# A change to a kernel

A Trainium2 kernel in raw Bass. Each change is traced through the code before it is run; then its result is given, and at the end why.

## The inputs

From the reference program:

~~~python
D_MODEL = 1024
BATCH = 1
SEQ = 128
DEPTH = 2
DEC_BATCH = 1
DEC_SEQ = 256
PAST_LEN = 128
GRID_W = 64
MOD_CHUNKS = 6
EPS = 1e-6
POOL_WIDTH = D_MODEL // 2
POOL_GROUPS = 4
POOL_GROUP_W = POOL_WIDTH // POOL_GROUPS
POOL_WINDOWS = (2, 4, 8, 16)
N_Q_HEADS = 8
N_KV_HEADS = 2
GQA_GROUP = N_Q_HEADS // N_KV_HEADS
HEAD_DIM = 64
ATTN_WIDTH = N_Q_HEADS * HEAD_DIM
KV_WIDTH = N_KV_HEADS * HEAD_DIM
WINDOW = 128
BLOCK = 128
ROPE_BASE = 10000.0
ATTN_SCALE = HEAD_DIM ** -0.5
SSD_HEADS = 16
SSD_HEADDIM = 64
SSD_INNER = SSD_HEADS * SSD_HEADDIM
SSD_GROUPS = 2
HEADS_PER_GROUP = SSD_HEADS // SSD_GROUPS
D_STATE = 128
CONV_W = 5
CHUNK = 128
CONV_CH = SSD_INNER + 2 * SSD_GROUPS * D_STATE
N_BRANCH = 3
D_FF = 4 * D_MODEL
IN_SIZES = (POOL_WIDTH, ATTN_WIDTH, KV_WIDTH, KV_WIDTH, SSD_INNER, CONV_CH, 2 * SSD_HEADS, N_BRANCH * D_MODEL)
IN_COLS = sum(IN_SIZES)
kernel_name = "hybrid_pool_swa_ssd_prefix_dit_step"
~~~

The reference program's inputs, by name, type and shape:

~~~text
x_prompt: float32 [1, 128, 1024]
x_sample: float32 [1, 256, 1024]
cache_k: float32 [1, 2, 128, 2, 64]
cache_v: float32 [1, 2, 128, 2, 64]
state_ssd: float32 [1, 2, 2, 16, 64, 128]
c: float32 [1, 1024]
c_ctx: float32 [1024]
w_mod: float32 [2, 1024, 6144]
b_mod: float32 [2, 6144]
norm1_g: float32 [2, 1024]
norm2_g: float32 [2, 1024]
w_in: float32 [2, 1024, 6944]
pool_w: float32 [2, 4, 128, 128]
pool_scale: float32 [2, 512]
w_pool_o: float32 [2, 512, 1024]
q_norm_g: float32 [2, 64]
k_norm_g: float32 [2, 64]
attn_sink: float32 [2, 8]
w_attn_o: float32 [2, 512, 1024]
conv_w: float32 [2, 5, 1536]
conv_b: float32 [2, 1536]
dt_bias: float32 [2, 2, 16]
a_log: float32 [2, 2, 16]
d_skip: float32 [2, 16]
ssd_norm_g: float32 [2, 1024]
w_ssd_o: float32 [2, 1024, 1024]
w_out: float32 [2, 1024, 1024]
w_mlp1: float32 [2, 1024, 4096]
w_mlp2: float32 [2, 4096, 1024]
~~~

## The kernel

This version passes the check below. Parts that the changes do not touch are left out, as marked.

~~~python
from contextlib import ExitStack
import numpy as np
import concourse.bass as bass
from concourse import mybir
F32 = mybir.dt.float32
F32R = mybir.dt.float32r
ALU = mybir.AluOpType
ACT = mybir.ActivationFunctionType
AX_X = mybir.AxisListType.X
P = 128
D = 1024
KT = D // P
DEPTH = 2
CTX = 128
LAT = 256
T = CTX + LAT
TT = T // P
EPS = 1e-6
HD = 64
NQ, NKV = 8, 2
NQK = NQ + NKV
# ... lines 22 to 25 left out
SH = 16
HG = 8
# ... lines 28 to 38 left out
PPW = 8 + CTX + 8 + LAT + 8
SEG = ((0, CTX), (CTX, T))
# ... lines 41 to 47 stand in the diff
    def run(l, name, n, first=0):
        return [(l, name, i) for i in range(first, first + n)]
# ... lines 50 to 55 left out
        fill = [u for name, n in POOL_FILL for u in run(l, name, n)]
# ... lines 57 to 118 left out
GATES = {"gpa": 0, "gpb": 1, "gaa": 2, "gab": 3, "gsa": 4, "gsb": 5}
GATED = {"poa": 0, "pob": 1, "aoa": 2, "aob": 3, "so": 4}
# ... lines 121 to 127 stand in the diff
def constants():
    out = np.zeros((P, CONST_COLS), np.float32)
    r = np.arange(P)
    def put(name, value):
        a, b = CONST[name]
        out[:value.shape[0], a:b] = value.reshape(value.shape[0], -1)
# ... lines 134 to 141 left out
    rope = np.zeros((P, 2, 2, HD), np.float32)
    for t in range(2):
        pos = t * P + r
        for half, at in enumerate((pos // GRID_W, pos % GRID_W)):
# ... lines 146 to 150 left out
    edge = np.zeros((P, 4, 2, 8), np.float32)
    for g, w in enumerate(WINDOWS):
        for i in range(8):
            edge[:, g, 0, i] = w / (min(i + w // 2, CTX) - max(i - w // 2, 0))
            at = CTX - 8 + i
# ... lines 156 to 161 stand in the diff
                  norm2_g, w_in, pool_w, pool_scale, w_pool_o, q_norm_g, k_norm_g, attn_sink, w_attn_o, conv_w,
                  conv_b, dt_bias, a_log, d_skip, ssd_norm_g, w_ssd_o, w_out, w_mlp1, w_mlp2,
                  y_prompt, y_sample, new_k, new_v, new_state):
    def rows(w):
# ... lines 166 to 184 left out
    with ExitStack() as ctx:
        def sb(name, shape, dt=F32):
            return ctx.enter_context(nc.sbuf_tensor(name, shape, dt))
# ... lines 188 to 190 left out
        def sem(name):
            return ctx.enter_context(nc.semaphore(name))
        slots = [sb_two_types(f"raw{i}", f"wlo{i}", [P, 1024]) for i in range(RAW)]
        raw, wlo = [r[:] for r, _ in slots], [w[:] for _, w in slots]
        whi = sb("whi", [P, WS, 1024], F32R)
        xT = sb("xT", [P, KT, T])
        def rows_of(name):
# ... lines 198 to 205 stand in the diff
        arena_g = sb("arena_g", [P, 4 * T + KT * T])
        arena_s = sb("arena_s", [P, 7680])
# ... lines 208 to 216 stand in the diff
        rows_b = sb("rows_b", [48, P])
        pcols = sb("pcol", [P, DEPTH, 148])
        pw = sb("pw", [P, 4, P])
        bcast = sb("bcast", [P, 216])
        kvc = sb("kvc", [P, 2, P])
        modcs = sb("modc", [P, DEPTH, 48, 2])
        coefs = sb("coef", [P, DEPTH, 2, KT, 2])
# ... lines 224 to 233 stand in the diff
        y_ps = ctx.enter_context(nc.psum_tensor("y_ps", [P, 2, 512], F32))
        aux = y_ps[:, 1, :]
        ybank = y_ps[:, 0, :]
        def const(name):
            a, b = CONST[name]
            return cst[:, a:b]
        ident, upper, lower, ones = const("ident"), const("upper"), const("lower"), const("ones")
# ... lines 241 to 246 stand in the diff
        modrow = arena_s[:, 4096 + 4 * PPW:4096 + 4 * PPW + 512]
        gate = [arena_g[:, k * T:(k + 1) * T] for k in range(4)]
        merged = arena_g[:, 4 * T:].rearrange("p (k t) -> p k t", k=KT)
# ... lines 250 to 252 left out
        ew = arena_s[:, 0:2048].rearrange("p (b h i) -> p b h i", b=2, h=HG)
# ... lines 254 to 262 left out
        pu = arena_s[:, 4096:4096 + 4 * PPW].rearrange("p (g t) -> p g t", g=4)
# ... lines 264 to 269 stand in the diff
            return (pcol[:, 0:60].rearrange("p (w j) -> p w j", w=CONV_W), pcol[:, 60:72], pcol[:, 72:80], pcol[:, 80:88],
# ... lines 271 to 273 left out
        (dtr, dtv, dta, dte, dtw, dtl, dtm, dtd, dtf, adt, acs, eac, etot, wdec) = [dts[:, i] for i in range(14)]
# ... lines 275 to 283 left out
        tri_ready, ctrans, csil_ready, c4_ready = (sem("tri_ready"), sem("ctrans"), sem("csil_ready"),
# ... lines 285 to 294 left out
        scores_ready, nbias_ready, probs_exp, sexp_ready, probs_ready = (sem("scores_ready"), sem("nbias_ready"),
                                                            sem("probs_exp"), sem("sexp_ready"), sem("probs_ready"))
# ... lines 297 to 299 left out
        cpad_ready, conv_ready, silu_ready, xtm_done, xtm_ready = (sem("cpad_ready"), sem("conv_ready"),
# ... lines 301 to 306 stand in the diff
        aux_done, aux_free = sem("aux_done"), sem("aux_free")
        cbm_ready, dtxd_ready, dtx_ready, xd_ready = sem("cbm_ready"), sem("dtxd_ready"), sem("dtx_ready"), sem("xd_ready")
        st_ready, stT_ready = sem("st_ready"), sem("stT_ready")
        seg_done, exp_ready, w_ready, ydiag_done, y_free = (sem("seg_done"), sem("exp_ready"), sem("w_ready"),
                                                            sem("ydiag_done"), sem("y_free"))
        state_loaded, state_staged, state_out = sem("state_loaded"), sem("state_staged"), sem("state_out")
        zs_ready, yz_ready, ysq_ready, yn_ready, ytrans, ssd_hi, ssd_ready = (sem("zs_ready"), sem("yz_ready"),
# ... lines 314 to 353 left out
        def tm_cols(i):
            return slice(i * P, (i + 1) * P)
        CV = ((0, P), (CTX + 2, CTX + 2 + P), (CTX + 2 + P, CVW))
        @block.sync
        def _(sp):
# ... lines 359 to 370 left out
            def wide(l, name, i, w, k0, c0):
                issue(l, name, i, w[k0:k0 + 256, c0:c0 + 512], 512)
# ... lines 373 to 495 left out
        def _(pe):
            pe.wait_ge(const_loaded, 48)
            nc.tensor.transpose(aux[:, 0:16], crow, ident[0:16, 0:16]).then_inc(ctrans, 1)
            pe.wait_ge(x_loaded, 32)
            for k in range(KT):
                if k >= 4:
                    pe.wait_ge(x_mlp, k - 3)
                for t in range(TT):
                    last = nc.tensor.transpose(bank[k % 4][:, tm_cols(t)], xbuf[:, t, tm_cols(k)], ident)
                last.then_inc(xtrans, 1)
# ... lines 506 to 512 stand in the diff
                    if before is not None:
                        signal, value = freed(before)
# ... lines 515 to 627 left out
                def scores(i):
# ... lines 629 to 632 left out
                    for h in range(2):
                        part = slice(64 * h, 64 * h + 64)
# ... lines 635 to 661 left out
                def pool_mix(g):
                    pe.wait_ge(pooled_ready, l * 4 + g + 1)
                    dst = claim((l, "pmix", g))
                    nc.tensor.matmul(dst[:, 0:CTX], pw[:, g, :], pu[:, g, 8:8 + CTX], start=True, stop=True,
                                     skip_group_check=True)
                    nc.tensor.matmul(dst[:, CTX:T], pw[:, g, :], pu[:, g, 16 + CTX:16 + T], start=True,
                                     stop=True, skip_group_check=True).then_inc(pmix_done, 1)
                fillers = [(name, i) for name, n in POOL_FILL + SSD_FILL for i in range(n)]
                filled = [0]
                def fill(n=1):
                    for _ in range(n):
                        name, i = fillers[filled[0]]
                        filled[0] += 1
                        if name in GATES:
                            gemm_cm(name, i, ahi, alo, 4 * (i % 2), i % 2 == 0, i % 2 == 1)
                            continue
                        if name == "poa" and i == 0:
                            pe.wait_ge(pmix_ready, l * 4 + 4)
                        if name == "aoa" and i == 0:
                            pe.wait_ge(attn_ready, l * 12 + 12)
                        gemm_cm(name, i, bhi, blo, 4 if name[0] == "a" else 0, True, True)
# ... lines 683 to 694 left out
                    pv(i)
                if l == 0:
# ... lines 697 to 702 stand in the diff
                        nc.tensor.matmul(aux[:, at:at + 16], tri[e], adt[:, at:at + 16], start=True, stop=True,
                                         skip_group_check=True)
                ins = nc.tensor.matmul(aux[:, 96:192], ones, adt, start=True, stop=True, skip_group_check=True)
                ins.then_inc(cum_done, 1)
                pe.wait_ge(decay_ready, l + 1)
# ... lines 708 to 731 stand in the diff
                    if e == 0:
# ... lines 733 to 739 left out
                for g in range(2):
# ... lines 741 to 750 left out
                    def yoff(n, t, e, s):
                        single(g, n)
                        a, b = CV[t]
                        nc.tensor.matmul(aux, bc_cm[:, 2 + g, a:b], st[:, s, :], start=True, stop=True).then_inc(aux_done, 1)
                    slot = SSD_SLOTS[g]
                    single(g, 0)
                    for t, (a, b) in enumerate(CV):
# ... lines 758 to 792 stand in the diff
                    fill(slot[9])
                    yoff(10, 1, 1, 3)
                    fill(slot[10])
# ... lines 796 to 802 left out
                    gemm_tm("z", i, 512)
                for i in range(4):
                    gemm_cm("gsb", i, ahi, alo, 4 * (i % 2), i % 2 == 0, i % 2 == 1)
                pe.wait_ge(yn_ready, l * TT + TT)
                pe.wait_ge(exp_ready, (l + 1) * 12)
                pe.wait_ge(aux_free, (l + 1) * 26)
                spare = (seg_ps[:, 0, :], seg_ps[:, 1, :], ybank, aux)
                for k in range(KT):
                    if k >= 4:
                        pe.wait_ge(ssd_ready, l * KT + k - 3)
                    for t in range(TT):
# ... lines 814 to 856 left out
            for k in range(KT):
                if k >= 4:
                    pe.wait_ge(out_staged, k - 3)
                for t in range(TT):
                    ins = nc.tensor.transpose(bank[k % 4][:, tm_cols(t)], xT[:, k, tm_cols(t)], ident)
                ins.then_inc(ytm_done, 1)
# ... lines 863 to 870 stand in the diff
            nc.scalar.activation(csil[:].rearrange("p v k -> p (v k)"), aux[:, 0:16], ACT.Silu).then_inc(csil_ready, 1)
# ... lines 872 to 876 left out
            def weights_to(end):
                while split[0] < end:
# ... lines 879 to 886 left out
                    nc.scalar.copy(dst, src).then_inc(hi_ready, 1)
                    split[0] += 1
            for l in range(DEPTH):
# ... lines 890 to 892 left out
                def done(name, i, m=None, of=l):
                    act.wait_ge(gemm_step, step_end(of, name, i, m))
                def squares(of, norm, k):
# ... lines 896 to 901 left out
                    nc.scalar.activation(tb[:, k % 2, 0:T], xT[:, k, :], ACT.Square).then_inc(sq_ready, 1)
# ... lines 903 to 939 left out
                for t in range(TT):
# ... lines 941 to 943 left out
                    nc.scalar.copy(val[:, t, :], src[:, 128:256]).then_inc(qkv_ready, 1)
                    nc.scalar.copy(dtr[:, t * 32:t * 32 + 32], src[:, 256:KVD_COLS]).then_inc(kvd_ready, 1)
                ahead("q", 3)
                for t in range(TT):
                    done("q", 3, t)
                    nc.scalar.copy(qk[:, t, 0:512], bank[BANKS[l, "q", t][0]][:]).then_inc(qkv_ready, 1)
                def conv_in(b):
                    ahead("xbc", 2 * b + 1)
                    for m in range(2):
# ... lines 953 to 958 left out
                        nc.scalar.copy(cpad[:, j % 2, 4 + CTX:4 + T], src[:, CTX:T]).then_inc(cpad_ready, 1)
                def conv_out(b):
                    for j in (2 * b, 2 * b + 1):
                        act.wait_ge(conv_ready, l * 12 + j + 1)
                        dst = tb[:, 2 + j % 2, 0:CVW] if j < 8 else bc_cm[:, j - 8, :]
                        nc.scalar.activation(dst, tb[:, 2 + j % 2, 0:CVW], ACT.Silu).then_inc(silu_ready, 1)
                def x_copies(b):
                    for j in (2 * b, 2 * b + 1):
# ... lines 967 to 969 left out
                        nc.scalar.copy(dst, src).then_inc(xtm_ready, 1)
                act.wait_ge(pads_zeroed, (l + 1) * 6)
                for b in range(6):
# ... lines 973 to 976 left out
                    if b == 0:
                        act.wait_ge(qkss_ready, l + 1)
                        nc.scalar.activation(rsq, ssq, ACT.Sqrt, bias=eps, scale=1.0 / HD).then_inc(qkroot_ready, 1)
                for b in range(2):
                    ahead("pool", 2 * b + 1)
                    for m in range(2):
                        done("pool", 2 * b + 1, m)
                        g = 2 * b + m
# ... lines 985 to 997 stand in the diff
                    nc.scalar.copy(kdup[:, n, :].rearrange("p (h a d) -> p h a d", h=2, a=2),
                                          src.rearrange("p (h d) -> p h d", h=2).unsqueeze(2).to_broadcast([P, 2, 2, 64]))\
                        .then_inc(kdup_ready, 1)
                for t in range(TT):
                    act.wait_ge(qkT_done, l * 5 + t + 1)
                    nc.scalar.copy(qT[:, :, tm_cols(t)], qkT_at[t].rearrange("p (h t) -> p h t", h=4)).then_inc(qkT_ready, 1)
                for kv in range(2):
                    act.wait_ge(qkT_done, l * 5 + 4 + kv)
                    nc.scalar.copy(kT[:, kv, :], qkT_at[3 + kv]).then_inc(qkT_ready, 1)
                def prob_exp(i):
# ... lines 1008 to 1012 left out
                    for h in range(2):
                        nc.scalar.activation(prob[:, h, 0:n], seg_ps[:, h, 0:n], ACT.Exp, bias=nbias[:, h:h + 1], scale=SCALE,
                                             accum_out=den[:, h:h + 1]).then_inc(probs_exp, 1)
                    act.wait_ge(sadd_ready, l * 12 + i + 1)
                    nc.scalar.activation(sexp, sadd, ACT.Exp).then_inc(sexp_ready, 1)
                def attn_round(i):
                    t, hp = i // 4, i % 4
                    act.wait_ge(pv_done, l * 12 + i + 1)
                    nc.scalar.copy(bhi[4 + hp][:, tm_cols(t)], ybank[:, 384:512]).then_inc(attn_hi, 1)
                def pool_round(g):
                    act.wait_ge(pmix_done, l * 4 + g + 1)
                    src = bank[BANKS[l, "pmix", g][0]]
                    nc.scalar.activation(bhi[g][:, :], src[:, 0:T], ACT.Copy, scale=pscol[:, g:g + 1]).then_inc(pmix_hi, 1)
# ... lines 1026 to 1045 left out
                def fill(n=1):
                    for _ in range(n):
                        name, i = filler[filled[0]]
                        filled[0] += 1
                        ahead(name, i)
                        if name in GATES and i % 2 == 1:
                            gate_rows(name, i)
                prob_exp(0)
                for i in range(12):
# ... lines 1055 to 1057 left out
                    nc.scalar.copy(probT[:, :, 0:n * P], y_ps[:, :, 0:n * P]).then_inc(pT_ready, 1)
                    if i < 11:
                        prob_exp(i + 1)
                    if 4 <= i < 8:
                        pool_round(i - 4)
# ... lines 1063 to 1068 stand in the diff
                nc.scalar.activation(etot, aux[:, 96:192], ACT.Exp).then_inc(acs_ready, 1)
                act.wait_ge(rem_ready, l + 1)
                nc.scalar.activation(wdec, dtm, ACT.Exp).then_inc(decay_ready, 1)
                def seg_exp(g, i):
                    act.wait_ge(seg_done, (l * 2 + g) * 6 + i + 1)
                    if i >= 2 or g:
                        act.wait_ge(ydiag_done, (l * 2 + g) * 6 + i - 1)
                    nc.scalar.activation(ew[:, i % 2].rearrange("p h i -> p (h i)"), seg_ps[:].rearrange("p b n -> p (b n)"),
                                         ACT.Exp).then_inc(exp_ready, 1)
                def evac(g, n, dst, signal):
                    act.wait_ge(aux_done, (l * 2 + g) * 13 + n + 1)
                    nc.scalar.copy(dst, aux).then_inc(signal, 1)
                    return signal
                for g in range(2):
                    def keep(n, dst, signal, value):
                        evac(g, n, dst, signal)
# ... lines 1085 to 1092 stand in the diff
                    keep(2, st[:, 1, :], st_ready, (l * 2 + g) * 2 + 2)
                    seg_exp(g, 2)
                    fill(slot[2])
# ... lines 1096 to 1118 left out
                for t in range(TT):
                    if t == 2:
                        act.wait_ge(ysq_ready, l * TT + 1)
# ... lines 1122 to 1125 left out
                act.wait_ge(ysq_ready, (l + 1) * TT)
                nc.scalar.activation(yrs, ysum, ACT.Sqrt, bias=eps, scale=1.0 / INNER).then_inc(yroot_ready, 1)
# ... lines 1128 to 1130 left out
                for k in range(KT):
                    act.wait_ge(ytrans, l * KT + k + 1)
                    spare = (seg_ps[:, 0, :], seg_ps[:, 1, :], ybank, aux)[k % 4]
                    nc.scalar.activation(ahi[k][:, :], spare[:, 0:T], ACT.Copy, scale=ssdcol[:, k:k + 1]).then_inc(ssd_hi, 1)
# ... lines 1135 to 1174 left out
        def _(dve):
# ... lines 1176 to 1180 left out
            def link(ins):
                linked[0] += 1
                ins.then_inc(dve_link, 1)
                dve.wait_ge(dve_link, linked[0])
# ... lines 1185 to 1194 left out
            for l in range(DEPTH):
# ... lines 1196 to 1199 left out
                def done(name, i, m=None):
                    dve.wait_ge(gemm_step, step_end(l, name, i, m))
# ... lines 1202 to 1256 left out
                def conv(b):
                    ahead("xbc", 2 * b + 1)
                    for j in (2 * b, 2 * b + 1):
# ... lines 1260 to 1266 left out
                        for w in range(1, CONV_W):
                            ins = nc.vector.scalar_tensor_tensor(row, src[:, w:w + CVW], convw[:, w, j:j + 1], row, ALU.mult, ALU.add)
# ... lines 1269 to 1271 left out
                def qk_norm():
                    dve.wait_ge(qksq_ready, l + 1)
                    heads = [P, TT, NQK, HD]
                    nc.vector.tensor_reduce(ssq, rtmp.rearrange("p t (h d) -> p t h d", d=HD), AX_X, ALU.add).then_inc(qkss_ready, 1)
# ... lines 1276 to 1281 left out
                    for t in range(TT):
                        nc.vector.tensor_tensor(qkh[:, t, 0:8], qkh[:, t, 0:8], qg.unsqueeze(1).to_broadcast([P, 8, HD]), ALU.mult)
                        ins = nc.vector.tensor_tensor(qkh[:, t, 8:10], qkh[:, t, 8:10], kg.unsqueeze(1).to_broadcast([P, 2, HD]),
# ... lines 1285 to 1287 left out
                def qk_rope():
                    qkh = qk.rearrange("p t (h d) -> p t h d", d=HD)
                    rt = rtmp.rearrange("p t (h d) -> p t h d", d=HD)
                    for t in (1, 2):
                        link(nc.vector.tensor_tensor(rt[:, 0], qkh[:, t], rope[:, t - 1, 0:1, :].to_broadcast([P, NQK, HD]), ALU.mult))
                        dve.wait_ge(qkrot_half, l * 4 + 2 * t)
                        ins = nc.vector.tensor_tensor(qkh[:, t], rt[:, 0], rt[:, t], ALU.add)
                        if t == 1:
                            link(ins)
                    ins.then_inc(qkrot_ready, 1)
                def softplus():
# ... lines 1299 to 1324 stand in the diff
                qk_rope()
# ... lines 1326 to 1330 left out
                def head_max(i):
# ... lines 1332 to 1338 left out
                    nc.vector.tensor_tensor(sadd, nbias, sink[:, 2 * hp:2 * hp + 2], ALU.add).then_inc(sadd_ready, 1)
# ... lines 1340 to 1347 left out
                def attn_rest(i):
                    t, hp = i // 4, i % 4
                    dve.wait_ge(attn_hi, l * 12 + i + 1)
                    nc.vector.tensor_tensor(blo[4 + hp][:, tm_cols(t)], ybank[:, 384:512], bhi[4 + hp][:, tm_cols(t)].bitcast(F32),
                                            ALU.subtract).then_inc(attn_ready, 1)
                def pooled(g):
                    dve.wait_ge(pwin_ready, l * 4 + g + 1)
                    a, b = 8, 16 + T
                    nc.vector.scalar_tensor_tensor(pu[:, g, a:b], pwin[:, g % 2, a:b], 1.0 / WINDOWS[g], pu[:, g, a:b],
                                                   ALU.mult, ALU.subtract).then_inc(pooled_ready, 1)
                def pool_rest(g):
                    dve.wait_ge(pmix_hi, l * 4 + g + 1)
                    nc.vector.scalar_tensor_tensor(blo[g][:, :], bank[BANKS[l, "pmix", g][0]][:, 0:T], pscol[:, g:g + 1],
                                                   bhi[g][:, :].bitcast(F32), ALU.mult, ALU.subtract).then_inc(pmix_ready, 1)
# ... lines 1362 to 1367 left out
                def fill(n=1):
                    for _ in range(n):
                        name, i = filler[filled[0]]
                        filled[0] += 1
                        ahead(name, i)
                        if name not in GATED:
                            continue
                        half, attn = name[2] == "b", name[0] == "a"
                        for m in range(2):
                            k = 4 * half + 2 * i + m
                            at = 8 * attn + k
                            done(name, i, m)
                            gated(k, at, (l, name, 2 * i + m), mtmp if attn else merged[:, k, :], gate[k % 4] if attn else merged[:, k, :])
                            if attn:
                                dve.wait_ge(gated_ready, l * 24 + at + 1)
                                link(nc.vector.tensor_tensor(merged[:, k, :], merged[:, k, :], mtmp, ALU.add))
# ... lines 1384 to 1386 left out
                for i in range(12):
# ... lines 1388 to 1395 left out
                    if i >= 8:
# ... lines 1397 to 1402 stand in the diff
                nc.vector.tensor_tensor(wdec, wdec, dta, ALU.mult).then_inc(wdec_ready, 1)
# ... lines 1404 to 1410 stand in the diff
                    return values[:, a:a + 8].unsqueeze(2).to_broadcast([P, HG, HD])
                def heads(rows):
                    return rows.rearrange("p (h d) -> p h d", d=HD)
                def next_state(g, n, t, e, src, dst):
# ... lines 1415 to 1417 left out
                    nc.vector.tensor_tensor(st[:, dst, :], st[:, dst, :], aux, ALU.add).then_inc(aux_free, 1)
                def y_diag(g, t):
# ... lines 1420 to 1422 left out
                    nc.vector.tensor_tensor(xbuf[:, t, cols], xbuf[:, t, cols], ybank, ALU.add).then_inc(y_free, 1)
                    dve.wait_ge(y_free, (l * 2 + g) * 3 + t + 1)
                def y_off(g, n, t, e):
                    cols = slice(g * 512, g * 512 + 512)
                    dve.wait_ge(aux_done, (l * 2 + g) * 13 + n + 1)
                    nc.vector.tensor_tensor(heads(ytmp), heads(aux), per_head(eac, t, e, g), ALU.mult).then_inc(aux_free, 1)
                    dve.wait_ge(aux_free, (l * 2 + g) * 13 + n + 1)
                    link(nc.vector.tensor_tensor(xbuf[:, t, cols], xbuf[:, t, cols], ytmp, ALU.add))
                for g in range(2):
# ... lines 1432 to 1442 stand in the diff
                    fill(slot[2])
                    next_state(g, 3, 2, 1, 1, 3)
                    fill(slot[3])
# ... lines 1446 to 1474 left out
                for t in range(TT):
                    nc.vector.tensor_scalar(xbuf[:, t, :], xbuf[:, t, :], yrs[:, t:t + 1], None, ALU.mult).then_inc(yn_ready, 1)
                ahead("gsb", 3)
                for k in range(KT):
                    dve.wait_ge(ssd_hi, l * KT + k + 1)
                    spare = (seg_ps[:, 0, :], seg_ps[:, 1, :], ybank, aux)[k % 4]
                    nc.vector.scalar_tensor_tensor(alo[k][:, :], spare[:, 0:T], ssdcol[:, k:k + 1], ahi[k][:, :].bitcast(F32),
                                                   ALU.mult, ALU.subtract).then_inc(ssd_ready, 1)
# ... lines 1483 to 1493 left out
                def add_to_x(k, gain, psum, signal):
                    for v, (a, b) in enumerate(SEG):
                        ins = nc.vector.scalar_tensor_tensor(xT[:, k, a:b], psum[:, a:b], modc[:, gain + k, v:v + 1], xT[:, k, a:b],
# ... lines 1497 to 1505 left out
                for q in range(4):
                    for b in range(4):
                        ahead("mlp", 16 * q + 2 * b + 1)
                        for m in range(2):
# ... lines 1510 to 1516 left out
                            nc.vector.tensor_tensor(blo[k][:, :], row, bhi[k][:, :].bitcast(F32), ALU.subtract).then_inc(hid_ready, 1)
# ... lines 1518 to 1526 left out
        def _(pool):
            pool_links = [0]
            def link(ins):
                pool_links[0] += 1
                ins.then_inc(pool_link, 1)
                pool.wait_ge(pool_link, pool_links[0])
            for l in range(DEPTH):
                pool.wait_ge(qkv_ready, (l + 1) * 6)
                nc.gpsimd.tensor_tensor(rtmp, qk, qk, ALU.mult).then_inc(qksq_ready, 1)
                pool.wait_ge(qkn_ready, l + 1)
                for t in (1, 2):
# ... lines 1538 to 1540 left out
                    for j in range(2):
                        half = s[:, :, j, :].unsqueeze(1).to_broadcast([P, NQK, 2, 16])
# ... lines 1543 to 1545 left out
                for g in range(4):
# ... lines 1547 to 1557 left out
                    s = pwin[:, g % 2, :]
                    for a, b in ((8, 8 + CTX), (16 + CTX, 16 + T)):
# ... lines 1560 to 1565 stand in the diff
                    return nc.gpsimd.tensor_tensor(dst.rearrange("p (h d) -> p h d", d=HD),
                                                   xbuf[:, t, g * 512:g * 512 + 512].rearrange("p (h d) -> p h d", d=HD),
                                                   values[:, a:a + 8].unsqueeze(2).to_broadcast([P, HG, HD]), ALU.mult)
                def dtx_rows(g, t):
# ... lines 1570 to 1572 left out
                    weighted(dtx[:, 1, :], dta, g, t, 1).then_inc(dtx_ready, 1)
                def skip_rows(g, t):
                    pool.wait_ge(dtx_ready, (l * 2 + g) * 3 + t + 1)
                    pool.wait_ge(dtxd_ready, (l * 2 + g) * 4 + 4)
                    rows = xbuf[:, t, g * 512:g * 512 + 512].rearrange("p (h d) -> p h d", d=HD)
                    nc.gpsimd.tensor_tensor(rows, rows, dskip[:, g * 8:g * 8 + 8].unsqueeze(2).to_broadcast([P, HG, HD]), ALU.mult)\
                        .then_inc(xd_ready, 1)
                for g in range(2):
                    def to_end(buf, t, e, n):
# ... lines 1582 to 1595 stand in the diff
        "w_in", "pool_w", "pool_scale", "w_pool_o", "q_norm_g", "k_norm_g", "attn_sink", "w_attn_o", "conv_w", "conv_b",
# ... lines 1597 to 1613 left out
~~~

## The check

Each version is built for the chip and then run in the instruction-level simulator with its race detector on. The run must end, and the outputs must be finite and agree with the reference within bounds. A version can fail by a data race, a semaphore race, a deadlock, NaN or inf, wrong values, a read of memory that it has not written, or a refusal by the build. The simulator fills memory that was never written with NaN and refuses most reads of bytes that still belong to an earlier tile. The race detector takes semaphore waits and drains, with what follows from them, as order. Queue order serves between TensorE's matmuls and transposes, except in the row-tile case below; on another engine it does not order a compute instruction's write after an earlier compute instruction's read, whatever the distance. It also counts as data races, when nothing orders them, two engines on one PSUM bank and 32-partition quadrant, reads included; two matmuls from different row tiles of one tiling mode into one bank and quadrant; and two Pool instructions in which different Q7 cores both read or both write the same 16 partitions, the cores being counted from each operand's start partition. A wait on an engine's compute instruction covers its earlier compute instructions. Most reads of SBUF or PSUM bytes last written under another tensor's name are refused, padding included.

## Change 1, to the kernel above

~~~diff
--- before.py
+++ after.py
@@ -41,7 +41,7 @@
 STEPS_OF = {"mod1": 1, "mod2": 1, "kvd": 3, "q": 3, "z": 3}
 POOL_FILL = (("gpa", 4), ("gpb", 4), ("poa", 2), ("pob", 2))
 SSD_FILL = (("gaa", 4), ("aoa", 2), ("gab", 4), ("aob", 2), ("gsa", 4))
-SSD_SLOTS = ((1, 1, 1, 1, 0, 1, 1, 1, 1, 0, 0, 0, 0), (1, 1, 1, 1, 0, 1, 1, 1, 1, 0, 0, 0, 0))
+SSD_SLOTS = ((2, 1, 1, 1, 0, 1, 1, 1, 0, 0, 0, 0, 0), (1, 1, 1, 1, 0, 1, 1, 1, 1, 0, 0, 0, 0))
 MOD_LATE = 10
 MOD_AT = {16 * q + j: 7 * q + j // 2 for q in range(4) for j in range(1, 15, 2)}
 def unit_order():
@@ -121,7 +121,7 @@
 CONST = {}
 _c = 0
 for _name, _n in (("ident", P), ("upper", P), ("lower", P), ("ones", P), ("mask1", P), ("mask2", P),
-                  ("rope", 2 * 2 * HD), ("edge", 4 * 16), ("comb", 16), ("eps", 1)):
+                  ("rope", 2 * 2 * HD), ("edge", 4 * 16), ("comb", 16), ("eps", 1), ("slot", 10)):
     CONST[_name] = (_c, _c + _n)
     _c += _n
 CONST_COLS = _c
@@ -156,6 +156,9 @@
             edge[:, g, 1, i] = w / (min(at + w // 2, CTX) - max(at - w // 2, 0))
     put("edge", edge)
     put("eps", np.full((P, 1), EPS, np.float32))
+    kinds = np.zeros((6, 8), np.float32)
+    kinds[:, 0:4] = ((1, -1, -1, 1), (0, 1, 0, -1), (0, 0, 1, 1), (1, 1, 0, 0), (1, 1, 0, 0), (0, 0, 1, 1))
+    put("slot", np.concatenate([kinds[:, r % 32 // 4].T, (r[:, None] % 4 == np.arange(4)[None, :]).astype(np.float32)], 1))
     put("comb", np.tile(np.kron(np.eye(8), [[1, 0], [0, 1], [1, 0], [0, 1]]), (4, 1)).astype(np.float32))
     return out
 def backbone_step(nc, consts, x_prompt, x_sample, cache_k, cache_v, state_ssd, c, c_ctx, w_mod, b_mod, norm1_g,
@@ -198,8 +201,8 @@
             t = sb(name, [P, KT, T], F32R)
             return [t[:, k, :] for k in range(KT)]
         ahi, alo = rows_of("ahi"), rows_of("alo")
-        bhi = rows_of("bhi")
-        blo = [sb(f"blo{k}", [P, T], F32R)[:] for k in range(4)]
+        bhi_all, blo_low = sb("bhi", [P, KT, T], F32R), sb("blo", [P, 4, T], F32R)
+        bhi, blo = [bhi_all[:, k, :] for k in range(KT)], [blo_low[:, k, :] for k in range(4)]
         gate2_blo = [sb_two_types(f"gate2_{k}", f"blo{k}", [P, T]) for k in range(4, 8)]
         gate2 = [g[:] for g, _ in gate2_blo]
         blo += [lo[:] for _, lo in gate2_blo]
@@ -208,9 +211,8 @@
         xbuf = sb("xbuf", [P, TT, INNER])
         bc_cm = sb("bc_cm", [P, 4, CVW])
         b_tm = sb("b_tm", [P, TT, 2 * P])
-        cbs = sb("cbs", [P, TT, P])
+        cbs = sb("cbs", [P, 2, TT, P])
         cst = sb("cst", [P, CONST_COLS])
-        tri_r = sb("tri_r", [P, 2, P], F32R)
         mask_r = sb("mask_r", [P, 3, P], F32R)
         tb = sb("tb", [P, 4, 392])
         rows_a = sb("rows_a", [100, P])
@@ -224,10 +226,6 @@
         csil = sb("csil", [P, 2, KT])
         c4 = sb("c4", [P, KT * 60])
         dts = sb("dts", [P, 14, TT * 2 * SH])
-        adt_hi = sb("adt_hi", [P, TT * 2 * SH], F32R)
-        adt_lo = sb("adt_lo", [P, TT * 2 * SH], F32R)
-        nadt_hi = sb("nadt_hi", [P, TT * 2 * SH], F32R)
-        nadt_lo = sb("nadt_lo", [P, TT * 2 * SH], F32R)
         small = sb("small", [P, 112])
         bank = [ctx.enter_context(nc.psum_tensor(f"bank{i}", [P, 512], F32)) for i in range(4)]
         seg_ps = ctx.enter_context(nc.psum_tensor("seg_ps", [P, 2, 512], F32))
@@ -241,6 +239,8 @@
         rope = const("rope").rearrange("p (t s d) -> p t s d", t=2, s=2)
         edge = const("edge").rearrange("p (g e i) -> p g e i", g=4, e=2)
         comb, eps = const("comb"), const("eps")
+        hi_part, full_part, keep_row, unit_row, keep_col, unit_col = (const("slot")[:, i:i + 1] for i in range(6))
+        own_head = const("slot")[:, 6:10]
         tri = (upper, lower)
         qkT_at = (seg_ps[:, 0, :], seg_ps[:, 1, :], ybank, aux, seg_ps[:, 0, :])
         crow = arena_s[0:16, 0:P]
@@ -264,6 +264,12 @@
         pwin = arena_s[:, 4096 + 4 * PPW:4096 + 6 * PPW].rearrange("p (g t) -> p g t", g=2)
         cpad = arena_s[:, 6544:6544 + 2 * CPW].rearrange("p (j t) -> p j t", j=2)
         mtmp = tb[:, 2, 0:T]
+        acs_hi = bhi_all[:, 2:4, :].rearrange("p k t -> p (k t)")
+        acs_col = bhi_all[:, 2:4, :].rearrange("p k t -> p (k t)").rearrange("p (i n) -> p i n", n=P)
+        acs_row = bhi_all[:, 0:2, :].rearrange("p k t -> p (k t)")
+        adt_slots = tb[:].rearrange("p a b -> p (a b)")[:, 0:6 * P]
+        acs_part = tb[:].rearrange("p a b -> p (a b)")[:, 784:784 + 6 * P]
+        spread = blo_low[:].rearrange("p k t -> p (k t)")[:, 0:8 * P].rearrange("p (b h i) -> p b h i", b=2, h=4)
         ytmp = tb[:].rearrange("p a b -> p (a b)")[:, 0:512]
         def columns(l):
             pcol = pcols[:, l, :]
@@ -301,6 +307,8 @@
                                                    sem("silu_ready"), sem("xtm_done"), sem("xtm_ready"))
         pu_ready, pooled_ready, pmix_done, pmix_hi, pmix_ready = (sem("pu_ready"), sem("pooled_ready"),
                                                    sem("pmix_done"), sem("pmix_hi"), sem("pmix_ready"))
+        acsT_done, acsT_ready, rows_ready, spread_ready = (sem("acsT_done"), sem("acsT_ready"), sem("rows_ready"),
+                                                           sem("spread_ready"))
         dt_step, dt_act, adt_ready, cum_done, acs_ready, rem_ready, decay_ready, wdec_ready = (
             sem("dt_step"), sem("dt_act"), sem("adt_ready"), sem("cum_done"), sem("acs_ready"), sem("rem_ready"),
             sem("decay_ready"), sem("wdec_ready"))
@@ -506,7 +514,7 @@
             pe.wait_ge(x_mlp, KT)
             pe.wait_ge(csil_ready, 1)
             pe.wait_ge(c4_ready, 2)
-            pe.wait_ge(tri_ready, 4)
+            pe.wait_ge(tri_ready, 3)
             for l in range(DEPTH):
                 def claim(tile):
                     b, before = BANKS[tile]
@@ -697,6 +705,11 @@
                     mod_columns(0, 1)
                 pe.wait_ge(modc_ready, l * 2 + 2)
                 pe.wait_ge(adt_ready, l + 1)
+                pe.wait_ge(probs_exp, l * 24 + 24)
+                for i in range(6):
+                    ins = nc.tensor.matmul(seg_ps[:, i // 4, tm_cols(i % 4)], adt_slots[:, tm_cols(i)], tri[i % 2], start=True, stop=True,
+                                           skip_group_check=True)
+                ins.then_inc(acsT_done, 1)
                 for t in range(TT):
                     for e in range(2):
                         at = t * 32 + e * 16
@@ -708,24 +721,14 @@
                 def single(g, n):
                     if n or g:
                         pe.wait_ge(aux_free, (l * 2 + g) * 13 + n)
-                def seg(g, i, t, e):
+                def seg(g, i):
                     if i or g:
                         pe.wait_ge(exp_ready, (l * 2 + g) * 6 + i)
-                    if i == 0 and g == 0:
-                        pe.wait_ge(probs_exp, l * 24 + 24)
-                    m = tri_r[:, e, :]
+                    pe.wait_ge(spread_ready, (l * 2 + g) * 6 + i + 1)
                     for half in range(2):
-                        a = t * 32 + e * 16 + g * 8 + half * 4
-                        dst = seg_ps[:, half, :].rearrange("p (h i) -> p h i", h=4)
-                        nc.tensor.matmul(dst, mask_r[:, 0, :], mask_r[:, 2 - e, :].unsqueeze(1).to_broadcast([P, 4, P]),
-                                         start=True, stop=False, skip_group_check=True)
-                        for part in (nadt_hi, nadt_lo):
-                            nc.tensor.matmul(dst, m, part[:, a:a + 4].unsqueeze(2).to_broadcast([P, 4, P]), start=False,
-                                             stop=False, skip_group_check=True)
-                        for h in range(4):
-                            for n, part in enumerate((adt_hi, adt_lo)):
-                                ins = nc.tensor.matmul(dst[:, h], part[:, a + h:a + h + 1].to_broadcast([P, P]), m,
-                                                       start=False, stop=h == 3 and n == 1, skip_group_check=True)
+                        part = slice(64 * g + 32 * half, 64 * g + 32 * half + 32)
+                        ins = nc.tensor.matmul(seg_ps[:, half, :], acs_row[part, tm_cols(i)],
+                                               spread[part, i % 2].rearrange("p h i -> p (h i)"), start=True, stop=True)
                     ins.then_inc(seg_done, 1)
                 def ydiag(g, t, e):
                     pe.wait_ge(w_ready, (l * 2 + g) * 6 + 2 * t + e + 1)
@@ -758,35 +761,35 @@
                         ins = nc.tensor.matmul(aux[:, tm_cols(t)], bc_cm[:, g, a:b], bc_cm[:, 2 + g, a:b], start=True, stop=True,
                                                skip_group_check=True)
                     ins.then_inc(aux_done, 1)
-                    seg(g, 0, 0, 0)
                     fill(slot[0])
+                    seg(g, 0)
                     pe.wait_ge(state_loaded, (l * 2 + g + 1) * 32)
                     transposes4(1, stage[:, 1])
-                    seg(g, 1, 0, 1)
+                    seg(g, 1)
                     fill(slot[1])
                     transposes4(2, stage[:, 2])
                     ydiag(g, 0, 0)
-                    seg(g, 2, 1, 0)
+                    seg(g, 2)
                     fill(slot[2])
                     ydiag(g, 0, 1)
                     state_sum(3, 2)
                     fill(slot[3])
                     state_sum(4, 1)
-                    seg(g, 3, 1, 1)
+                    seg(g, 3)
                     fill(slot[4])
                     state_sum(5, 0)
                     ydiag(g, 1, 0)
                     fill(slot[5])
                     pe.wait_ge(stT_ready, (l * 2 + g) * 2 + 1)
                     transposes4(6, stage[:, 0])
-                    seg(g, 4, 2, 0)
+                    seg(g, 4)
                     fill(slot[6])
                     ydiag(g, 1, 1)
                     state_sum(7, 0)
                     fill(slot[7])
                     pe.wait_ge(stT_ready, (l * 2 + g) * 2 + 2)
                     transposes4(8, stage[:, 0])
-                    seg(g, 5, 2, 1)
+                    seg(g, 5)
                     fill(slot[8])
                     ydiag(g, 2, 0)
                     yoff(9, 1, 0, 0)
@@ -863,8 +866,6 @@
         @block.scalar
         def _(act):
             act.wait_ge(const_loaded, 48)
-            nc.scalar.copy(tri_r[:], cst[:, CONST["upper"][0]:CONST["lower"][1]].rearrange("p (s n) -> p s n", s=2))\
-                .then_inc(tri_ready, 1)
             for n, name in enumerate(("ident", "mask1", "mask2")):
                 nc.scalar.copy(mask_r[:, n, :], const(name)).then_inc(tri_ready, 1)
             act.wait_ge(ctrans, 1)
@@ -985,13 +986,11 @@
                         src = bank[BANKS[l, "pool", g][0]]
                         nc.scalar.copy(pu[:, g, 8:8 + CTX], src[:, 0:CTX])
                         nc.scalar.copy(pu[:, g, 16 + CTX:16 + T], src[:, CTX:T]).then_inc(pu_ready, 1)
-                act.wait_ge(dt_step, l * 5 + 2)
+                act.wait_ge(dt_step, l * 3 + 2)
                 nc.scalar.activation(dte, dta, ACT.Exp, scale=-1.0).then_inc(dt_act, 1)
                 nc.scalar.activation(dtf[:, 0:32], alog, ACT.Exp).then_inc(dt_act, 1)
-                act.wait_ge(dt_step, l * 5 + 3)
+                act.wait_ge(dt_step, l * 3 + 3)
                 nc.scalar.activation(dtl, dtw, ACT.Ln).then_inc(dt_act, 1)
-                act.wait_ge(dt_step, l * 5 + 5)
-                nc.scalar.copy(adt_hi[:], adt).then_inc(dt_act, 1)
                 act.wait_ge(qkrot_ready, l + 1)
                 act.wait_ge(param_loaded, (l + 1) * 9 * 16)
                 for n, src in enumerate((qk[:, 1, 512:640], qk[:, 2, 512:640], kvc[:, 0, :], qk[:, 0, 512:640])):
@@ -1063,6 +1062,11 @@
                     attn_round(i)
                 if l == 0:
                     mod_rows(0, 1)
+                act.wait_ge(acsT_done, l + 1)
+                done("pob", 1)
+                acsT = seg_ps[:].rearrange("p b n -> p (b n)")[:, 0:6 * P]
+                nc.scalar.copy(acs_hi, acsT).then_inc(acsT_ready, 1)
+                nc.scalar.activation(acs_part, acsT, ACT.Copy, scale=full_part).then_inc(acsT_ready, 1)
                 act.wait_ge(cum_done, l + 1)
                 nc.scalar.copy(acs, aux[:, 0:96]).then_inc(acs_ready, 1)
                 nc.scalar.activation(eac, aux[:, 0:96], ACT.Exp).then_inc(acs_ready, 1)
@@ -1085,8 +1089,8 @@
                         act.wait_ge(signal, value)
                         act.sem_inc(aux_free, 1)
                     slot = SSD_SLOTS[g]
+                    fill(slot[0])
                     seg_exp(g, 0)
-                    fill(slot[0])
                     keep(1, st[:, 0, :], st_ready, (l * 2 + g) * 2 + 1)
                     seg_exp(g, 1)
                     fill(slot[1])
@@ -1299,26 +1303,22 @@
                     by_t = lambda v: v.rearrange("p (t h) -> p t h", t=TT)
                     wide = lambda v: v.unsqueeze(1).to_broadcast([P, TT, 2 * SH])
                     nc.vector.tensor_tensor(by_t(dtv), by_t(dtr), wide(dtb), ALU.add).then_inc(dt_step, 1)
-                    dve.wait_ge(dt_step, l * 5 + 1)
+                    dve.wait_ge(dt_step, l * 3 + 1)
                     nc.vector.scalar_tensor_tensor(dta, dtv, -1.0, dtv, ALU.mult, ALU.max).then_inc(dt_step, 1)
-                    dve.wait_ge(dt_act, l * 4 + 1)
+                    dve.wait_ge(dt_act, l * 3 + 1)
                     nc.vector.tensor_scalar(dtw, dte, 1.0, None, ALU.add).then_inc(dt_step, 1)
-                    dve.wait_ge(dt_step, l * 5 + 3)
+                    dve.wait_ge(dt_step, l * 3 + 3)
                     link(nc.vector.tensor_scalar(dtm, dtw, 1.0, None, ALU.is_equal))
                     link(nc.vector.scalar_tensor_tensor(dtd, dtw, -1.0, dtm, ALU.add, ALU.add))
                     link(nc.vector.reciprocal(dtd, dtd))
-                    dve.wait_ge(dt_act, l * 4 + 3)
+                    dve.wait_ge(dt_act, l * 3 + 3)
                     link(nc.vector.tensor_tensor(dtl, dtl, dtd, ALU.mult))
                     link(nc.vector.tensor_tensor(dtl, dtl, dtm, ALU.add))
                     link(nc.vector.tensor_tensor(dtl, dtl, dte, ALU.mult))
-                    nc.vector.scalar_tensor_tensor(dta, dtv, 0.0, dtl, ALU.max, ALU.add).then_inc(dt_step, 1)
-                    dve.wait_ge(dt_step, l * 5 + 4)
-                    nc.vector.scalar_tensor_tensor(by_t(adt), by_t(dta), -1.0, wide(dtf[:, 0:32]), ALU.mult, ALU.mult)\
-                        .then_inc(dt_step, 1)
-                    dve.wait_ge(dt_act, l * 4 + 4)
-                    link(nc.vector.tensor_tensor(adt_lo[:], adt, adt_hi[:].bitcast(F32), ALU.subtract))
-                    nc.vector.tensor_scalar(nadt_hi[:], adt_hi[:].bitcast(F32), -1.0, None, ALU.mult)
-                    nc.vector.tensor_scalar(nadt_lo[:], adt_lo[:].bitcast(F32), -1.0, None, ALU.mult).then_inc(adt_ready, 1)
+                    link(nc.vector.scalar_tensor_tensor(dta, dtv, 0.0, dtl, ALU.max, ALU.add))
+                    link(nc.vector.scalar_tensor_tensor(by_t(adt), by_t(dta), -1.0, wide(dtf[:, 0:32]), ALU.mult, ALU.mult))
+                    nc.vector.tensor_copy(adt_slots.rearrange("p (i s h) -> p i s h", s=8, h=4), adt.rearrange("p (i h) -> p i h", h=4)
+                                          .unsqueeze(2).to_broadcast([P, 24, 8, 4])).then_inc(adt_ready, 1)
                 conv(0)
                 qk_norm()
                 conv(1)
@@ -1397,6 +1397,11 @@
                         fill()
                 if l == 0:
                     modulation(0, 1)
+                dve.wait_ge(acsT_ready, l * 2 + 2)
+                link(nc.vector.scalar_tensor_tensor(acs_row, acs_hi.bitcast(F32), hi_part, acs_part, ALU.mult, ALU.add))
+                nc.vector.tensor_scalar(acs_hi, acs_row.bitcast(F32), keep_col, unit_col, ALU.mult, ALU.add).then_inc(rows_ready, 1)
+                dve.wait_ge(rows_ready, l * 2 + 1)
+                nc.vector.tensor_scalar(acs_row, acs_row.bitcast(F32), keep_row, unit_row, ALU.mult, ALU.add).then_inc(rows_ready, 1)
                 dve.wait_ge(acs_ready, l * 3 + 3)
                 nc.vector.tensor_tensor(dtm, aux[:, 96:192], acs, ALU.subtract).then_inc(rem_ready, 1)
                 dve.wait_ge(decay_ready, l + 1)
@@ -1404,7 +1409,7 @@
                 def weigh(g, i):
                     t, e = i // 2, i % 2
                     dve.wait_ge(exp_ready, (l * 2 + g) * 6 + i + 1)
-                    nc.vector.scalar_tensor_tensor(ew[:, e], ew[:, e], 1.0, cbs[:, t, :].unsqueeze(1).to_broadcast([P, HG, P]),
+                    nc.vector.scalar_tensor_tensor(ew[:, e], ew[:, e], 1.0, cbs[:, e, t, :].unsqueeze(1).to_broadcast([P, HG, P]),
                                                    ALU.min, ALU.mult).then_inc(w_ready, 1)
                 def per_head(values, t, e, g):
                     a = t * 32 + e * 16 + g * 8
@@ -1432,11 +1437,14 @@
                     dve.wait_ge(aux_done, (l * 2 + g) * 13 + 1)
                     if g:
                         dve.wait_ge(w_ready, (l * 2 + g) * 6)
-                    nc.vector.tensor_copy(cbs[:].rearrange("p t n -> p (t n)"), aux[:, 0:T]).then_inc(aux_free, 1)
+                    for e in range(2):
+                        ins = nc.vector.tensor_tensor(cbs[:, e], aux[:, 0:T].rearrange("p (t n) -> p t n", t=TT),
+                                                      tri[e].unsqueeze(1).to_broadcast([P, TT, P]), ALU.mult)
+                    ins.then_inc(aux_free, 1)
                     dve.wait_ge(aux_free, (l * 2 + g) * 13 + 1)
                     slot = SSD_SLOTS[g]
+                    fill(slot[0])
                     weigh(g, 0)
-                    fill(slot[0])
                     weigh(g, 1)
                     fill(slot[1])
                     weigh(g, 2)
@@ -1560,6 +1568,14 @@
                         ends = s[:, a:b].rearrange("p (e i) -> p e i", i=8)[:, ::(b - a) // 8 - 1, :]
                         ins = nc.gpsimd.tensor_tensor(ends, ends, edge[:, g], ALU.mult)
                     ins.then_inc(pwin_ready, 1)
+                def spread_rows(g, i):
+                    if i >= 2 or g:
+                        pool.wait_ge(seg_done, (l * 2 + g) * 6 + i - 1)
+                    nc.gpsimd.tensor_tensor(spread[:, i % 2], acs_col[:, i, :].bitcast(F32).unsqueeze(1).to_broadcast([P, 4, P]),
+                                            own_head.unsqueeze(2).to_broadcast([P, 4, P]), ALU.mult).then_inc(spread_ready, 1)
+                pool.wait_ge(rows_ready, l * 2 + 2)
+                spread_rows(0, 0)
+                spread_rows(0, 1)
                 pool.wait_ge(wdec_ready, l + 1)
                 def weighted(dst, values, g, t, e):
                     a = t * 32 + e * 16 + g * 8
@@ -1582,14 +1598,21 @@
                         if n is not None:
                             pool.wait_ge(aux_done, (l * 2 + g) * 13 + n)
                         weighted(dtxd[:, buf, :], wdec, g, t, e).then_inc(dtxd_ready, 1)
+                    if g:
+                        spread_rows(g, 0)
+                        spread_rows(g, 1)
                     dtx_rows(g, 0)
+                    spread_rows(g, 2)
                     to_end(0, 2, 1, None if g == 0 else -13 + 6)
                     to_end(1, 1, 0, None if g == 0 else -13 + 8)
+                    spread_rows(g, 3)
                     to_end(0, 0, 0, 4)
                     to_end(1, 0, 1, 5)
                     skip_rows(g, 0)
+                    spread_rows(g, 4)
                     dtx_rows(g, 1)
                     skip_rows(g, 1)
+                    spread_rows(g, 5)
                     dtx_rows(g, 2)
                     skip_rows(g, 2)
 _INS = ["x_prompt", "x_sample", "cache_k", "cache_v", "state_ssd", "c", "c_ctx", "w_mod", "b_mod", "norm1_g", "norm2_g",
~~~

### Trace

1. The diff, in order.
- `SSD_SLOTS[0]`: slot 0 goes from 1 to 2, slot 8 from 1 to 0.
- `CONST` gains "slot", 10 columns, filled from `kinds` and a head selector.
- `blo[0:4]` becomes a single tensor; `cbs` doubles; `tri_r`, `adt_hi/lo` and `nadt_hi/lo` go.
- Views: `acs_row` (bhi 0,1), `acs_hi`/`acs_col` (bhi 2,3), `adt_slots` and `acs_part` in `tb`, `spread` in `blo_low`.
- Semaphores: `acsT_done`, `acsT_ready`, `rows_ready`, `spread_ready`; `tri_ready` target 3.
- PE: six cumulative matmuls into `seg_ps`; `seg` becomes two K=32 matmuls; fill moves before `seg(g, 0)`.
- Act: two evacuations, new `dt_step` values, fill moved. DVE: row building, masked `cbs`, new softplus tail, fill moved. Pool: `spread_rows`.

2. Slot arithmetic. The old tuple sums to 8, the new one to 2+1+1+1+0+1+1+1 = 8. Both groups give 16 = 4+2+4+2+4 fillers. PE, Act and DVE all run `fill(slot[0])` before seg 0, exp 0 and weigh 0. The order agrees.

3. Constants. `kinds[:, r % 32 // 4].T` is [128, 6] and the selector [128, 4], giving 10 columns. For s = 0..3: hi_part 1,-1,-1,1; full_part 0,1,0,-1; all are 0 for s = 4..7. The indices 0..5 and 6:10 match.

4. Slots. `adt` has 96 columns as 24 blocks of 4. The copy repeats each block 8 times, giving 6 groups of 128 with r = 64g + 32half + 4s + h. Matmul i yields, at row r and column j, the inclusive sum of adt with `tri[i % 2]`, and i = 2t+e. Bank 0 of `seg_ps` holds i = 0..3, bank 1 i = 4,5, which flattens to 0:768.

5. Algebra. `acs_row` = hi_part*hi + part: s0 hi, s1 lo, s2 -hi, s3 -lo. The column operand becomes hi, lo, 1, 1; the row operand 1, 1, -hi, -lo; rows s4..7 are zero in both. The product over 32 rows is acs_i - acs_j on partition j, for head h only through `own_head`. The old code gave the same sum: -acs_j from `nadt`, acs_i from `adt`.

6. Is the mask preserved? `cbs` has the B position on partitions and C on the free axis. e = 0 multiplies by upper, e = 1 by lower, the triangles that define the sums. The masks' own contents are left out. An invalid entry now has a positive exponent; `ALU.min` with 1.0 comes before the multiply, so even +inf becomes 1 and then 0. Whether the exponent passes about 88 depends on undisplayed `dt` and `a_log` values. The outputs stay finite, though an intermediate inf remains a risk.

7. Do the `bhi`/`blo` aliases collide with pool projections? PE reads rows 0..3 for "poa" and "pob". Act runs `done("pob", 1)` before writing `acs_hi`. DVE writes `acs_row` after `acsT_ready` l*2+2, and Pool writes `spread` after `rows_ready` l*2+2, so both follow. "aoa" uses offset 4, rows 4..7, outside the views.

8. Does `tb` collide? `adt_slots` is 0:768 (rows 0,1 end at 784); `acs_part` is 784:1552 of 1568. Conv rows and `mtmp` use rows 2,3. Act's silu reads of those rows precede Act copies such as `qkT_ready` that PE and later Act waits cover. DVE's read of `acs_part` is under `link`, so the later `mtmp` write is ordered. `ytmp` writes follow `aux_done`, later than the PE reads of `adt_slots`. Users of rows 0,1 in omitted lines cannot be judged; the printed squares belong to the norms.

9. DVE row building. The first write is linked, the second reads `acs_row` and overwrites `acs_hi`, incrementing `rows_ready` to 1. The wait for l*2+1 comes before `acs_row` is overwritten in place. In layer 1 the values are 3 and 4. This same-engine write after read is closed.

10. `seg_ps`. PE waits `probs_exp` 24 or 48 before the cumulative matmuls. `seg(0, 0)` waits for spread 1, hence rows, hence both Act evacuations. Later segs wait `exp_ready`. Act reads `seg_ps` while PE writes `aux`, another bank.

11. Row tiles. Group 0 uses rows 0:32 into bank 0 and 32:64 into bank 1; group 1 uses 64:96 and 96:128. The two halves never share a bank. `seg(1, 0)` waits `exp_ready` 6, which follows `seg_done` 6, so row tile 2 in bank 0 is ordered after row tile 0. The Trainium skill's tensor engine page has starts 0/32/64/96 as row tiles and in-order matmul completion, so the increment on half 1 covers half 0. Both operands are F32R with equal start partitions, and N = 512 fits one bank.

12. Spread buffers. `spread_rows(0, 2)` waits `seg_done` 1, buffer 0's last reader; (0, 5) waits 4. (1, 0) waits 5 and (1, 1) waits 6. In layer 1, (0, 0) has no such wait but `rows_ready` follows all of layer 0. Twelve increments per layer match (l*2+g)*6+i+1. All operands start at partition 0, so Q7 cores keep their own partitions, and none is PSUM.

13. Deadlock walk, g = 0. Spreads 0 and 1 precede `wdec_ready`, which does not need seg. Pool: dtx 0, spread 2 (seg 0 done), two to_end, spread 3 (seg 1), to_end after aux 4 and 5, skip 0, spread 4 (seg 2), dtx 1, skip 1, spread 5 (seg 3), dtx 2. PE needs dtx 0 for `ydiag(0,0)`, spread 2 for seg 2, dtxd for state sums 3 and 4, spread 3 for seg 3, dtx 1 for `ydiag(1,0)` and spread 5 for seg 5. Each Pool item precedes its use and waits only for earlier PE or Pool work. No cycle appears.

14. Softplus counts. `dt_step` increments are dtv, dta, dtw: 3. `dt_act`: dte, dtf, dtl: 3. All waits use l*3. `tri_ready` has three increments. The rest is linked, and `adt_ready` on the copy covers `adt`.

15. `cbs`. Each multiply has one PSUM input. Group 1 waits `w_ready` 6 before overwriting, and the `aux_free` wait covers both writes. Space: 1536+40 bytes added, 1024+1536 removed, so it shrinks.

16. Weighing. No fault is established. The riskiest new access is the reuse of `bhi` rows 0..3, closed by `done("pob", 1)` and the chain through `rows_ready`. Residual doubt lies in an overflowing exp as an intermediate and in unseen users of `tb`. The forecast is a pass.

Verdict before the run: it passes the check (chance of passing: 69 in 100).

### Result

The version produced NaN or inf.

~~~text
NonfiniteError: dt.float32@seg_ps_set:[[1024, 128], [1, 1024]]_acted has 1510 nonfinite elements, 1.15203857421875%
~~~

## Trying a fix

Step 6's intermediate inf is the fault: the `_acted` tensor over `seg_ps`, [128, 1024], is `seg_exp`'s result, checked before `ALU.min`. The 1510 elements are 1.152% of 131072, not whole rows or columns. The dropped `mask_r` matmul must bound exponents again; queue order places it without new signals.

~~~diff
--- before.py
+++ after.py
@@ -728,6 +728,10 @@
                     for half in range(2):
                         part = slice(64 * g + 32 * half, 64 * g + 32 * half + 32)
+                        dst = seg_ps[:, half, :].rearrange("p (h i) -> p h i", h=4)
+                        nc.tensor.matmul(dst, mask_r[:, 0, :], mask_r[:, 2 - i % 2, :].unsqueeze(1).to_broadcast([P, 4, P]),
+                                         start=True, stop=False, skip_group_check=True)
                         ins = nc.tensor.matmul(seg_ps[:, half, :], acs_row[part, tm_cols(i)],
-                                               spread[part, i % 2].rearrange("p h i -> p (h i)"), start=True, stop=True)
+                                               spread[part, i % 2].rearrange("p h i -> p (h i)"), start=False, stop=True,
+                                               skip_group_check=True)
                     ins.then_inc(seg_done, 1)
                 def ydiag(g, t, e):
~~~

The mask matmul again precedes the difference `acs_i - acs_j`, so masked exponents match the passing kernel's and exp stays finite. Both waits come before it, and no semaphore count or space total moves. The new risk is a full-height matmul followed by a 32-row one in the same bank: they belong to different tiling modes, so queue order should serve. Wrong values hidden by the first failure remain possible. Chance of passing: 82 in 100.

The patched version passed the check.

The pass bears out overflow in the masked-out triangle and shows that a full-height matmul followed by a 32-row one in its bank is accepted; the patched version was not run on a chip. It cures the fault. It relies on left-out mask values and gives up part of the change: two mask matmuls return per `seg`. The cause's "must bound exponents again" is too strong: a bound on the input of `ACT.Exp` would serve too.

## Why change 1 failed

The deciding rule is the stated check, which fails a version by NaN or inf; the message shows that it also refuses inf on the way, even one that a later min and a zero factor remove. Before the change, `mask_r[:, 0, :]` against `mask_r[:, 2 - e, :]` protected the exp, likely by far negative values. On a chip (not run), min(inf, 1) = 1 times the zero of `tri[e]` would likely give the right 0; this rests on the code's arithmetic.

The trace in hindsight. Step 6 reached the place and let it go. Its argument that "even +inf becomes 1 and then 0" protects the output, while the check also refuses inf on the way. Step 16 then called it mere "residual doubt" and forecast a pass.

Step 5 is false where it says the old code gave the same sum: the deleted `seg` lines began each block with the mask matmul, and nothing in the K = 32 product of change 1 replaced it before the exp. The patched version puts it back.

The input ranges are not printed, but the scale was open to an estimate. A block sums up to 128 terms of softplus times exp(`alog`), so an average of about 0.7 per step is enough to pass 88.

No second fault showed once the overflow was cured. The slot count of step 2 and the semaphore counts of step 14 hold on recount.

To carry over. When a mask moves from before an exp to a multiply after it, bound the exponents of the masked-out entries no later than the input of the exp, unless they are known to stay below its overflow. A later min or zero factor does not help where the check refuses inf in intermediates.
